# A change to a kernel

A Trainium2 kernel in raw Bass. Each change is traced through the code before it is run; then its result is given, and at the end why.

## The inputs

From the reference program:

~~~python
D_MODEL = 1024
BATCH = 1
SEQ = 1024
DEPTH = 1
NORM_EPS = 1e-6
GLA_HEADS = 4
GLA_DK = 64
GLA_DV = 128
GLA_GATE_RANK = 16
GLA_GATE_TEMP = 16.0
GLA_CHUNK = 64
GLA_KW = GLA_HEADS * GLA_DK
GLA_VW = GLA_HEADS * GLA_DV
HGRN_HEADS = 4
HGRN_DIM = 128
HGRN_CHUNK = 64
HGRN_W = HGRN_HEADS * HGRN_DIM
SSM_D_INNER = D_MODEL
SSM_HEAD_DIM = 64
SSM_HEADS = SSM_D_INNER // SSM_HEAD_DIM
SSM_GROUPS = 4
SSM_STATE = 128
SSM_CONV = 4
SSM_CHUNK = 128
SSM_CONV_DIM = SSM_D_INNER + 2 * SSM_GROUPS * SSM_STATE
N_BRANCHES = 3
MOE_GROUPS = 4
MOE_EXPERTS_PER_GROUP = 8
MOE_EXPERTS = MOE_GROUPS * MOE_EXPERTS_PER_GROUP
MOE_TOP_K = 2
MOE_FF = 512
MOE_BLOCK = 128
IN_SPLITS = (GLA_KW, GLA_KW, GLA_VW, GLA_GATE_RANK, GLA_VW,
             HGRN_W, HGRN_W, HGRN_W, HGRN_W,
             SSM_D_INNER, SSM_CONV_DIM, SSM_HEADS,
             N_BRANCHES * D_MODEL)
kernel_name = "hybrid_gla_hgrn2_ssd_hmoe"
~~~

The reference program's inputs, by name, type and shape:

~~~text
x: float32 [1, 1024, 1024]
norm1_w: float32 [1, 1024]
w_in: float32 [1, 1024, 9760]
gla_gk_up: float32 [1, 16, 256]
gla_gk_bias: float32 [1, 256]
gla_norm_w: float32 [1, 512]
hgrn_lb_logits: float32 [1, 512]
hgrn_norm_w: float32 [1, 512]
ssm_conv_w: float32 [1, 4, 2048]
ssm_conv_b: float32 [1, 2048]
ssm_dt_bias: float32 [1, 16]
ssm_a_log: float32 [1, 16]
ssm_d: float32 [1, 16]
ssm_norm_w: float32 [1, 1024]
w_br_gla: float32 [1, 512, 1024]
w_br_hgrn: float32 [1, 512, 1024]
w_br_ssm: float32 [1, 1024, 1024]
w_out: float32 [1, 1024, 1024]
norm2_w: float32 [1, 1024]
router_group_w: float32 [1, 1024, 4]
router_group_b: float32 [1, 4]
router_expert_w: float32 [1, 1024, 32]
router_expert_b: float32 [1, 32]
moe_w_gate: float32 [1, 32, 1024, 512]
moe_w_up: float32 [1, 32, 1024, 512]
moe_w_down: float32 [1, 32, 512, 1024]
final_norm_w: float32 [1024]
~~~

## The kernel

This version passes the check below. Parts that the changes do not touch are left out, as marked.

~~~python
import math
from contextlib import ExitStack
import numpy as np
import concourse.bass as bass
from concourse import mybir
F32 = mybir.dt.float32
F32R = mybir.dt.float32r
I32 = mybir.dt.int32
U32 = mybir.dt.uint32
U8 = mybir.dt.uint8
ALU = mybir.AluOpType
ACT = mybir.ActivationFunctionType
AX = mybir.AxisListType
P = 128
T = 1024
D = 1024
CH = 128
NCH = T // CH
KT = D // P
EPS = 1e-6
EXP_LN_SET = "natural_log_exp_and_others"
GLA_HEADS, GLA_DK, GLA_DV, GLA_RANK, GLA_TEMP = 4, 64, 128, 16, 16.0
HG_HEADS, HG_DIM = 4, 128
SSM_HEADS, SSM_HD, SSM_GROUPS, SSM_STATE, SSM_CONV = 16, 64, 4, 128, 4
N_GROUPS, PER_GROUP = 4, 8
N_EXPERTS, FF = 32, 512
SLAB = 128
# ... lines 28 to 31 left out
COL = {}
_at = 0
for _name, _w in WIDTHS.items():
    COL[_name] = _at
    _at += _w
IN_W = _at
def semaphores(nc, ctx, older=()):
    made = list(older)
    def clear():
        numbers = sorted(s.num for s in made)
        first = [n for n in numbers if n - 1 not in numbers]
        last = [n for n in numbers if n + 1 not in numbers]
        for a, z in zip(first, last):
# ... lines 45 to 47 left out
    def sem(name):
        made.append(ctx.enter_context(nc.semaphore(name)))
# ... lines 50 to 56 stand in the diff
    def link(self, ins):
        self.n += 1
        ins.then_inc(self.sem, 1)
        self.eng.wait_ge(self.sem, self.base + self.n)
    def turn(self, i, each):
        self.base, self.n = i * each, 0
# ... lines 63 to 69 stand in the diff
    N_CHAIN = 1 + HF_T + GK_T
    N_PAR = 6
    PAIRS = [COL["hf"], COL["hf"] + PAIR, COL["gq"], COL["gk"], FIRST_PAIR]
    QK_T = 2 * PAIR // P
# ... lines 74 to 79 stand in the diff
        v_lo = sb("va_lo", [P, KT, P], F32R)
        xs = [sb(f"xs{b}", [P, T]) for b in range(2)]
# ... lines 82 to 100 left out
        ident0 = sem("ident0")
        ident_ready = sem("ident_ready")
        c_ready = sem("c_ready")
# ... lines 104 to 109 left out
        hi_ready = sem("hi_ready")
# ... lines 111 to 113 left out
        w_loaded = [sem(f"w_loaded{b}") for b in range(2)]
        v_split = sem("v_split")
        w_split = sem("w_split")
        mm_done = sem("mm_done")
# ... lines 118 to 135 left out
        dve_own = sem("dve_own")
        act_own = sem("act_own")
        pool_own = sem("pool_own")
# ... lines 139 to 360 left out
        def _(pe):
            def turn(c):
                pe.wait_ge(xn_ready, c + 1)
                read = c - 1 if c < NCH // 2 else c
                if read > 0:
                    pe.wait_ge(hf_ready, read)
                for k in range(KT):
                    ins = nc.tensor.transpose(turn_ps(c)[:, k * P:(k + 1) * P], x_n[c % 2][:, k * P:(k + 1) * P], ident[:])
                ins.then_inc(xT_ready, 1)
# ... lines 370 to 411 left out
            for g in range(GK_T):
                q = 1 + HF_T + g
                pe.wait_ge(acc_free, q - 2)
                for half in range(2):
                    hs = slice(half * 512, half * 512 + 512)
                    ins = nc.tensor.matmul(acc[q % 3][:, hs], gk_up[:, g * P:(g + 1) * P], glow[:, hs], start=True, stop=True)
# ... lines 418 to 578 stand in the diff
PREFIX, PER_CHUNK = 5, 5
def late_bank(h):
    if h < PREFIX:
        return 7 if h % 2 == 0 else 5
# ... lines 583 to 589 stand in the diff
    NS = NL + 2
# ... lines 591 to 597 left out
    with ExitStack() as ctx:
        sb = lambda name, shape, dt=F32: ctx.enter_context(nc.sbuf_tensor(name, shape, dt))
        sem = semaphores(nc, ctx, stored)
# ... lines 601 to 621 left out
        mask_f = sb("mask_f", [P, HALF])
# ... lines 623 to 628 stand in the diff
        psum = ctx.enter_context(nc.psum_tensor("psum", [P, 8, 512], F32))
        two = lambda n: psum[:, n:n + 2, :].rearrange("p a b -> p (a b)")
        sc_ps = [psum[:, 0, :], psum[:, 1, :]]
        inter_ps, mid_ps, o_ps = two(0), two(2), two(4)
# ... lines 633 to 647 left out
        mask_ready = sem("mask_ready")
# ... lines 649 to 654 stand in the diff
        l_loaded = [sem(f"l_loaded{b}") for b in range(2)]
# ... lines 656 to 705 left out
        passed = sem("passed")
        dve_own = sem("dve_own")
# ... lines 708 to 729 left out
                sp.dma_start(q_in[b][:, 4:8, :], tiles(dr["silu_a"][512:1024], c)).then_inc(qk_loaded[b], 16)
            def load_bc(c):
                sp.dma_start(bc_in[:], tiles(dr["xbc"][1024:2048], c)).then_inc(bc_loaded, 16)
# ... lines 733 to 736 left out
                sp.dma_start(x_in[:], tiles(dr["xbc"][0:1024], c)).then_inc(x_loaded, 16)
            def load_z(c):
                sp.dma_start(z_in[:], tiles(dr["silu_b"][512:1536], c)).then_inc(z_loaded, 16)
# ... lines 740 to 746 left out
                sp.dma_start(g_in[:, 0:4, :], tiles(dr["silu_a"][0:512], c)).then_inc(g_loaded, 16)
                sp.dma_start(g_in[:, 4:8, :], tiles(dr["silu_b"][0:512], c)).then_inc(g_loaded, 16)
# ... lines 749 to 797 left out
        def _(pool):
# ... lines 799 to 801 left out
            for lv, h in enumerate(LEVELS):
# ... lines 803 to 809 left out
                nc.gpsimd.affine_select(out=view, in_=view, compare_op=ALU.is_ge, fill=0.0, base=0,
                                        pattern=[[-2 * h, nb], [0, h]], channel_multiplier=1).then_inc(mask_sem, 1)
                n += 1
                pool.wait_ge(mask_sem, n)
                nc.gpsimd.affine_select(out=view, in_=view, compare_op=ALU.is_ge, fill=0.0, base=h - 1,
                                        pattern=[[2 * h, nb], [0, h]], channel_multiplier=-1).then_inc(mask_sem, 1)
# ... lines 816 to 818 left out
            nc.gpsimd.affine_select(out=tri[:], in_=tri[:], compare_op=ALU.is_ge, fill=0.0, base=0,
# ... lines 820 to 825 stand in the diff
            def late_load(t):
                if t >= 4:
                    act.wait_ge(l_split, t - 3)
                act.dma_start(l_raw[t % 2][:], io["w_gates"][t].rearrange("p (k n) -> p k n", k=KT)).then_inc(l_loaded[t % 2], 16)
# ... lines 830 to 939 left out
        def _(dve):
# ... lines 941 to 950 left out
            own.link(nc.vector.memset(state[:], 0.0))
            own.link(nc.vector.memset(hst[:], 0.0))
            own.link(nc.vector.memset(score[:], 0.0))
            for b in range(2):
                own.link(nc.vector.memset(k_lv[b][:], 0.0))
            for lv in range(NL):
                dve.wait_ge(mask_sem, 3 * lv + 3)
# ... lines 958 to 963 stand in the diff
            def intra_in(c, s):
                dve.wait_ge(intra_ready, 2 * c + s + 1)
                ks = slice(4 * s, 4 * s + 4)
                tt(yt[:, ks, :], ssm_ps.rearrange("p (k t) -> p k t", t=CH), yt[:, ks, :], ALU.add).then_inc(intra_used, 1)
# ... lines 968 to 1135 left out
        def _(pe):
# ... lines 1137 to 1212 left out
            def body(c):
# ... lines 1214 to 1279 left out
                for h, qa, a, r in heads():
                    ins = nc.tensor.matmul(mid_ps[r, a * P:(a + 1) * P], k_in[b][:, a, r], v_in[:, h, :], start=True, stop=True,
                                           skip_group_check=True)
# ... lines 1283 to 1290 left out
                ins.then_inc(ms_ready, 1)
# ... lines 1292 to 1297 stand in the diff
                                          ident[0:2 * SSM_HEADS, 0:2 * SSM_HEADS])
            ins.then_inc(tok_ps_ready, 1)
            fill((PREFIX - 1) * LATE_MM)
            pe.wait_ge(eps_ready, 1)
            pe.wait_ge(dve_own, 5)
            pe.wait_ge(const_ready, 3)
# ... lines 1304 to 1310 left out
GU, DN = 4, 2
# ... lines 1312 to 1316 left out
def merge_and_route(nc, io, dr, ident, w_raw, y_raw, recs, recs_in, kept_sem):
# ... lines 1318 to 1321 left out
    DM = D // P
# ... lines 1323 to 1325 left out
    BATCHES = ((0, 4), (4, 2), (6, 1), (7, 1))
# ... lines 1327 to 1333 stand in the diff
        return 2 <= n - DM < 2 + HC
    def steps_done(s):
        return s + 1 if s < DM + WP else s
    with ExitStack() as ctx:
        sb = lambda name, shape, dt=F32: ctx.enter_context(nc.sbuf_tensor(name, shape, dt))
        sem = semaphores(nc, ctx)
        y_hi, y_lo = sb("y_hi", [P, YK, HT], F32R), sb("y_lo", [P, YK, HT], F32R)
        w_hi = [sb(f"wb_hi{b}", [P, 2048], F32R) for b in range(2)]
        w_lo = [sb(f"wb_lo{b}", [P, 2048], F32R) for b in range(2)]
# ... lines 1343 to 1358 left out
        upper, ones = sb("upper", [P, P]), sb("ones", [P, P])
# ... lines 1360 to 1367 left out
        psum = ctx.enter_context(nc.psum_tensor("mpsum", [P, 8, 512], F32))
# ... lines 1369 to 1383 left out
        w_loaded = [sem(f"w_loaded{b}") for b in range(2)]
# ... lines 1385 to 1394 left out
        mm_done = sem("mm_done")
# ... lines 1396 to 1412 left out
        pool_own = sem("pool_own")
        const_ready = sem("const_ready")
# ... lines 1415 to 1428 left out
        dve_own = sem("dve_own")
# ... lines 1430 to 1437 left out
        first = lambda t: t[:, 0:W0]
# ... lines 1439 to 1532 left out
        def _(pool):
            nc.gpsimd.memset(h2T[:].rearrange("p k t -> p (k t)").bitcast(U32), EMPTY).then_inc(empty_ready, 1)
            nc.gpsimd.iota(it32[:], pattern=[[1, N_EXPERTS]], base=0, channel_multiplier=0, allow_small_or_imprecise_dtypes=True).then_inc(const_ready, 1)
            nc.gpsimd.iota(itg[:], pattern=[[1, N_GROUPS]], base=0, channel_multiplier=0, allow_small_or_imprecise_dtypes=True).then_inc(const_ready, 1)
            nc.gpsimd.iota(grp[:], pattern=[[1, N_GROUPS], [0, PER_GROUP]], base=0, channel_multiplier=0, allow_small_or_imprecise_dtypes=True).then_inc(const_ready, 1)
            nc.gpsimd.iota(tok[:], pattern=[[CH, NCH]], base=0, channel_multiplier=1, allow_small_or_imprecise_dtypes=True).then_inc(const_ready, 1)
            nc.gpsimd.iota(nth[:], pattern=[[0, 1]], base=1, channel_multiplier=1, allow_small_or_imprecise_dtypes=True).then_inc(const_ready, 1)
            nc.gpsimd.memset(ones[:], 1.0).then_inc(const_ready, 1)
            nc.gpsimd.memset(cst[:], EPS).then_inc(const_ready, 1)
# ... lines 1542 to 1548 stand in the diff
                y_piece(pool, p)
# ... lines 1550 to 1980 left out
        sb = lambda name, shape, dt=F32: ctx.enter_context(nc.sbuf_tensor(name, shape, dt))
        sem = semaphores(nc, ctx, [recs_in])
# ... lines 1983 to 2017 left out
        passed = sem("passed")
# ... lines 2019 to 2022 left out
        first = lambda e: e == 0
# ... lines 2024 to 2047 left out
            def body(e, b, turn):
                if not last(e):
                    gate_up(e + 1)
                down(e)
# ... lines 2052 to 2082 left out
            def body(e, b, turn):
                if e + 2 <= LAST:
                    gather(e + 2, b)
                if not first(e):
                    scatter(e - 1, 1 - b, turn - 1 + b)
# ... lines 2088 to 2116 left out
            def rows(e, b):
                act.wait_ge(xT_ready, e + 1)
                wait_past(act, gu_used, GU * e - GU)
                nc.scalar.copy(xT_hi[b][:].rearrange("p k t -> p (k t)"), xT_ps[:]).then_inc(xT_hi_ready, 1)
# ... lines 2121 to 2152 left out
            def rows(e, b):
                dve.wait_ge(xT_hi_ready, e + 1)
                nc.vector.tensor_tensor(xT_lo[b][:].rearrange("p k t -> p (k t)"), xT_ps[:],
                                        xT_hi[b][:].rearrange("p k t -> p (k t)").bitcast(F32), ALU.subtract).then_inc(xT_split, 1)
            def body(e, b, turn):
                if not last(e):
                    for p in range(3):
                        gate_up(e + 1, p)
                dve.wait_ge(silu_ready, e + 1)
                dve.wait_ge(gu_used, GU * e + GU)
                wait_past(dve, hT_ready, e)
                nc.vector.tensor_tensor(hid[:], u_ps[:], sg[:], ALU.mult).then_inc(hid_ready, 1)
                if not last(e):
                    gate_up(e + 1, 3)
                    rows(e + 1, 1 - b)
                for p in range(DN):
                    down(e, p)
                dve.wait_ge(hT_hi_ready, e + 1)
                nc.vector.tensor_tensor(hT_lo[:].rearrange("p k t -> p (k t)"), hT_ps[:],
                                        hT_hi[:].rearrange("p k t -> p (k t)").bitcast(F32), ALU.subtract).then_inc(hT_split, 1)
# ... lines 2173 to 2180 left out
            def rows(e, b, turn):
                pe.wait_ge(gathered[b], 16 * turn + 16)
                wait_past(pe, xT_split, e)
                for k in range(KT):
                    ins = nc.tensor.transpose(xT_ps[:, k * P:(k + 1) * P], xe[b][:, k * P:(k + 1) * P], ident[:])
                ins.then_inc(xT_ready, 1)
# ... lines 2187 to 2231 left out
        sb = lambda name, shape, dt=F32: ctx.enter_context(nc.sbuf_tensor(name, shape, dt))
        sem = semaphores(nc, ctx)
# ... lines 2234 to 2246 left out
        w_in = sem("w_in")
# ... lines 2248 to 2260 left out
        passed = sem("passed")
        block = ctx.enter_context(nc.Block())
        def slabs(eng, body, ahead=None, behind=None):
# ... lines 2264 to 2280 left out
            def body(n, place, expert):
                sp.wait_ge(slab_done, n + 1)
                one = bass.ds(expert, 1)
                sp.dma_start(rec[:].unsqueeze(1), dr["table"].rearrange("(s e) w -> s e w", e=N_EXPERTS)[bass.ds(place, SLAB), one, :])\
                    .then_inc(rec_in, 16)
                for w, p in ((wg, 0), (wu, GU // 2), (wdn, GU)):
                    sp.dma_start(w[:].rearrange("p k f -> p (k f)").rearrange("p (a m) -> p a m", a=2),
                                 io["moe"][one, p:p + 2].rearrange("o a p m -> p (o a) m")).then_inc(w_in, 16)
# ... lines 2289 to 2293 left out
            def body(n, place, expert):
                pool.wait_ge(rec_in, 16 * n + 16)
                pool.sem_inc(passed, 1)
                pool.indirect_dma_start(out=xe[:], out_offset=None, in_=dr["h2"],
                                        in_offset=bass.IndirectOffsetOnAxis(ap=rec[:, 0:1], axis=0),
                                        bounds_check=T - 1, oob_is_err=False).then_inc(gathered, 16)
                pool.wait_ge(y_ready, n + 1)
                pool.sem_inc(passed, 1)
                pool.indirect_dma_start(out=dr["pairs"], out_offset=bass.IndirectOffsetOnAxis(ap=rec[:, 1:2], axis=0),
                                        in_=ye[:], in_offset=None, bounds_check=2 * T - 1, oob_is_err=False)\
                    .then_inc(scattered, 16)
                pool.wait_ge(scattered, 16 * n + 16)
                pool.sem_inc(slab_done, 1)
# ... lines 2307 to 2317 left out
            def body(n, place, expert):
                act.wait_ge(xT_ready, n + 1)
                nc.scalar.copy(xT[:].rearrange("p k t -> p (k t)"), xT_ps[:]).then_inc(xT_sb, 1)
                act.wait_ge(gu_done, n + 1)
                nc.scalar.activation(sg[:], g_ps[:], ACT.Silu).then_inc(silu_ready, 1)
                act.wait_ge(hT_ready, n + 1)
                nc.scalar.copy(hT[:].rearrange("p k t -> p (k t)"), hT_ps[:]).then_inc(hT_sb, 1)
# ... lines 2325 to 2327 left out
            def body(n, place, expert):
                dve.wait_ge(silu_ready, n + 1)
                nc.vector.tensor_tensor(hid[:], u_ps[:], sg[:], ALU.mult).then_inc(hid_ready, 1)
                dve.wait_ge(d_done, n + 1)
                nc.vector.tensor_tensor(ye[:], y_ps[:], rec[:, 2:3].bitcast(F32).to_broadcast([P, D]), ALU.mult).then_inc(y_ready, 1)
# ... lines 2333 to 2357 left out
def finish(nc, out, ident, x2, final_w, pairs, pairs_in, kept_sems):
    ON_PE = (2, 3, 5, 6)
    with ExitStack() as ctx:
        sb = lambda name, shape, dt=F32: ctx.enter_context(nc.sbuf_tensor(name, shape, dt))
        sem = semaphores(nc, ctx, kept_sems)
# ... lines 2363 to 2365 left out
        both = [ctx.enter_context(nc.psum_tensor(f"both{b}", [P, D], F32)) for b in range(len(ON_PE))]
        c_ready = sem("c_ready")
# ... lines 2368 to 2371 left out
        stored = sem("stored")
        dve_own = sem("dve_own")
# ... lines 2374 to 2423 left out
def build(nc, io, out):
    dr = {name: nc.dram_tensor(f"s_{name}", shape, dt).ap() for name, shape, dt in (
# ... lines 2426 to 2435 left out
        ("x2", [T, D], F32), ("h2", [T, D], F32),
        ("table", [N_EXPERTS * T, 4], U32),
        ("work", [16, 2], I32),
# ... lines 2439 to 2457 stand in the diff
        recs_in = ctx.enter_context(nc.semaphore("recs_in"))
        kept_sems = []
        def kept_sem(name):
            kept_sems.append(ctx.enter_context(nc.semaphore(name)))
# ... lines 2462 to 2469 left out
        todo = ctx.enter_context(nc.sbuf_tensor("todo", [1, 2 * 16], I32, side="right"))
        pairs = [t[:].rearrange("p k f -> p (k f)").rearrange("p (a d) -> p a d", a=2) for t in gu_raw]
# ... lines 2472 to 2482 left out
        e, rows, cols = w.shape
# ... lines 2484 to 2489 left out
    w_in = layer["w_in"]
# ... lines 2491 to 2495 left out
    io = {name: nc.dram_tensor(name, a.shape, mybir.dt.from_np(a.dtype), kind="ExternalInput").ap() for name, a in layer.items()}
# ... lines 2497 to 2500 left out
~~~

## The check

Each version is built for the chip and then run in the instruction-level simulator with its race detector on. The run must end, and the outputs must be finite and agree with the reference within bounds. A version can fail by a data race, a semaphore race, a deadlock, NaN or inf, wrong values, a read of memory that it has not written, or a refusal by the build. The simulator fills memory that was never written with NaN and refuses most reads of bytes that still belong to an earlier tile.

## Change 1, to the kernel above

~~~diff
--- before.py
+++ after.py
@@ -50,7 +50,7 @@
         return made[-1]
     return sem
 PAIR = 256
-FIRST_PAIR = COL["gr"]
+FIRST_PAIR = COL["gv"]
 class Chain:
     def __init__(self, eng, sem):
         self.eng, self.sem, self.base, self.n = eng, sem, 0, 0
@@ -63,7 +63,7 @@
 def wait_past(eng, sem, value):
     if not isinstance(value, int) or value > 0:
         eng.wait_ge(sem, value)
-def norm1_and_decays(nc, io, dr, ident, h_hi, h_lo, w_raw, w_hi, w_lo, x_n, qk_stored):
+def norm1_and_decays(nc, io, dr, h_hi, h_lo, w_raw, w_hi, w_lo, x_n, qk_stored):
     HF_T = WIDTHS["hf"] // P
     GK_T = GLA_HEADS * GLA_DK // P
     DT = 32
@@ -74,6 +74,7 @@
     with ExitStack() as ctx:
         sb = lambda name, shape, dt=F32: ctx.enter_context(nc.sbuf_tensor(name, shape, dt))
         sem = semaphores(nc, ctx)
+        ident = sb("ident1", [P, P])
         h_f = [sb(f"h_f{b}", [P, KT, CH]) for b in range(2)]
         v_raw = sb("va_raw", [P, KT, P])
         v_hi = sb("va_hi", [P, KT, P], F32R)
@@ -418,161 +419,381 @@
                 ins.then_inc(mm_done, 1)
             for i in range(QK_T // 2):
                 pair(HF_T // 2 + i, N_CHAIN + 2 * i)
-PROJECT_STORES = 11
-def project(nc, io, dr, h_hi, h_lo, w_raw, w_hi, w_lo, l_raw, l_hi, l_lo, qk_stored, stored):
-    HEAD = [(FIRST_PAIR, "silu", dr["silu_a"][0:PAIR]), (FIRST_PAIR + PAIR, "silu", dr["silu_a"][PAIR:2 * PAIR])]
-    LOOPS = [(COL["hq"], 2, "silu", dr["silu_a"][512:1024]),
-             (COL["hg"], 6, "silu", dr["silu_b"]),
-             (COL["sxbc"], 8, "conv", dr["xbc"]),
-             (COL["gv"], 2, "tokens", dr["v"][:, 0:512]),
-             (COL["hi"], 2, "tokens", dr["v"][:, 512:1024])]
+PROJECT_STORES = 20
+def project(nc, io, dr, h_hi, h_lo, w_raw, w_hi, w_lo, rows_kept, l_raw, l_hi, l_lo, qk_stored, stored):
+    TOKENS = [(COL["gv"], dr["v"][:, 0:PAIR]), (COL["gv"] + PAIR, dr["v"][:, PAIR:2 * PAIR]),
+              (COL["hi"], dr["v"][:, 512:512 + PAIR]), (COL["hi"] + PAIR, dr["v"][:, 512 + PAIR:1024])]
+    ahead = lambda i, col, dram: [(col + n * PAIR, dram[n * PAIR:(n + 1) * PAIR]) for n in range(i)]
+    SILU = ahead(2, COL["gr"], dr["silu_a"][0:512]) + ahead(2, COL["hq"], dr["silu_a"][512:1024]) + ahead(6, COL["hg"], dr["silu_b"])
+    CONV = ahead(8, COL["sxbc"], dr["xbc"])
+    N = len(SILU) + len(CONV)
+    is_conv = lambda n: 0 <= n < 2 * len(CONV) and n % 2 == 1
+    STEPS = [CONV[n // 2] if is_conv(n) else SILU[n // 2 if n < 2 * len(CONV) else n - len(CONV)] for n in range(N)]
+    HEAD = 2
+    COLS = [TOKENS[0], TOKENS[1]] + STEPS + [TOKENS[2], TOKENS[3]]
     PAD = SSM_CONV - 1
     TAPS = SSM_CONV + 1
-    assert len(HEAD) + sum(n for _, n, _, _ in LOOPS) == 2 * PROJECT_STORES
+    G = 7
+    KH = KT // 2
+    S = 512
+    FRONT = 4
+    assert 2 * PROJECT_STORES == len(TOKENS) + 2 * N
     with ExitStack() as ctx:
         sb = lambda name, shape, dt=F32: ctx.enter_context(nc.sbuf_tensor(name, shape, dt))
         sem = semaphores(nc, ctx, qk_stored)
-        out = [sb(f"out{b}", [P, 2 * T]) for b in range(2)]
-        u = [sb(f"u{b}", [P, 2, T + PAD]) for b in range(2)]
-        tap = sb("tap", [P, 2, T])
-        taps = [sb(f"taps{b}", [P, 2, TAPS]) for b in range(2)]
+        whole = lambda ap: ap.rearrange("p b k n -> p (b k n)")
+        tiled = lambda ap: whole(ap).rearrange("p (k t) -> p k t", t=S)
+        out = [whole(l_raw), sb("out1", [P, 2 * T])[:]]
+        th = [sb(f"th{i}", [P, KH, S], F32R) for i in range(3)] + [tiled(l_hi)]
+        tl = [sb(f"tl{i}", [P, KH, S], F32R) for i in range(3)] + [tiled(l_lo)]
+        u = [rows_kept[:, 0:T + PAD], sb("u1", [P, T + PAD])[:]]
+        sum_w = rows_kept[:, T + 8:T + 8 + S].rearrange("p (k m) -> p k m", m=P)
+        taps = rows_kept[:, T + 8 + S:T + 8 + S + 4 * TAPS].rearrange("p (a k) -> p a k", k=TAPS)
+        rings = [w.rearrange("p b k n -> p (b k n)") for w in (w_hi, w_lo)]
+        slot_hi, slot_lo = ([r[:, i * S:(i + 1) * S].rearrange("p (k m) -> p k m", m=P) for i in range(G)] for r in rings)
+        t_raw = [out[1][:, i * S:(i + 1) * S] for i in range(4)]
+        f = [rows_kept[:, i * S:(i + 1) * S] for i in range(4)]
         ps = [ctx.enter_context(nc.psum_tensor(f"ps{b}", [P, 2 * T], F32)) for b in range(2)]
-        w_loaded = [sem(f"w_loaded{b}") for b in range(2)]
+        X, Y, Z = ([ps[b][:, i * S:(i + 1) * S] for b in range(2)] for i in range(3))
+        raw_loaded = [sem(f"raw_loaded{b}") for b in range(2)]
         taps_loaded = [sem(f"taps_loaded{b}") for b in range(2)]
+        t_ready = sem("t_ready")
+        t_hi_ready = sem("t_hi_ready")
+        t_split = sem("t_split")
+        tok_hi_ready = sem("tok_hi_ready")
+        tok_split = sem("tok_split")
+        tok_done = sem("tok_done")
+        tok_read = sem("tok_read")
+        s_ready = sem("s_ready")
         hi_ready = sem("hi_ready")
         split_ready = sem("split_ready")
-        mm_done = sem("mm_done")
+        prepared = sem("prepared")
+        group_done = sem("group_done")
+        snap_ready = sem("snap_ready")
+        c_ready = sem("c_ready")
+        x_read = sem("x_read")
         out_ready = sem("out_ready")
         pad_ready = sem("pad_ready")
-        u_ready = sem("u_ready")
+        tap_ready = sem("tap_ready")
         conv_ready = sem("conv_ready")
-        passed = sem("passed")
+        conv_sent = sem("conv_sent")
         late_loaded = sem("late_loaded")
         late_hi_ready = sem("late_hi_ready")
         dve_own = sem("dve_own")
         block = ctx.enter_context(nc.Block())
-        def steps(eng, body):
-            for t, (col, kind, dram) in enumerate(HEAD):
-                body(t, t % 2, 0, t // 2, col, kind, dram)
-            t0 = len(HEAD)
-            for col, n, kind, dram in LOOPS:
-                with eng.Fori(0, n // 2) as i:
-                    for b in range(2):
-                        body(2 * i + (t0 + b), b, 2 * i + b, i + t0 // 2, col, kind, dram)
-                t0 += n
-        def early(t, n):
-            return isinstance(t, int) and t < n
+        def block_of(n, i, j):
+            return w_raw[:, n % 2, j * KH:(j + 1) * KH, i * P:(i + 1) * P]
+        def source(n, g):
+            return (block_of(n, 0, 0), sum_w, sum_w, block_of(n, 0, 1), block_of(n, 1, 0), block_of(n, 0, 1), block_of(n, 1, 1))[g]
+        row = lambda n, a: out[n % 2][:, a * T:(a + 1) * T]
+        def place(n, a, half):
+            at = half * S
+            return u[a][:, PAD + at:PAD + at + S] if is_conv(n) else row(n, a)[:, at:at + S]
+        def row_free(eng, n):
+            eng.wait_ge(stored[n % 2], 16 + 32 * (n // 2))
+        convs = lambda n: n // 2
+        tap_col = lambda n, a, k: taps[:, convs(n) % 2 * 2 + a, k:k + 1]
         @block.sync
         def _(sp):
-            def body(t, b, j, turn, col, kind, dram):
-                if not early(t, 2):
-                    wait_past(sp, split_ready, t - 2)
-                if not early(t, 1):
-                    sp.dma_start(w_raw[b][:], io["w_in"][:, bass.ds(j * PAIR + col, PAIR)]
-                                 .rearrange("(k p) n -> p k n", p=P)).then_inc(w_loaded[b], 16)
-                if kind == "conv":
-                    sp.wait_ge(out_ready, t - 1)
-                    sp.dma_start(taps[b][:], io["taps"][bass.ds(j * PAIR, PAIR), :]
-                                 .rearrange("(a p) k -> p a k", p=P)).then_inc(taps_loaded[b], 16)
-            steps(sp, body)
+            for t in range(1, len(COLS)):
+                if t >= 3:
+                    sp.wait_ge(prepared, t - 2)
+                sp.dma_start(w_raw[:, t % 2], io["w_in"][:, COLS[t][0]:COLS[t][0] + PAIR]
+                             .rearrange("(k p) n -> p k n", p=P)).then_inc(raw_loaded[t % 2], 16)
+                n = t - HEAD
+                if is_conv(n):
+                    if convs(n) >= 2:
+                        sp.wait_ge(conv_sent, 2 * convs(n) - 2)
+                    q = convs(n)
+                    sp.dma_start(taps[:, q % 2 * 2:q % 2 * 2 + 2, :], io["taps"][q * PAIR:(q + 1) * PAIR, :]
+                                 .rearrange("(a p) k -> p a k", p=P)).then_inc(taps_loaded[q % 2], 16)
+        def loaded(eng, t):
+            eng.wait_ge(raw_loaded[t % 2], 16 * ((t + 1) // 2))
         @block.gpsimd
         def _(pool):
-            def body(t, b, j, turn, col, kind, dram):
-                if early(t, 1):
-                    return
-                wait_past(pool, w_loaded[b], 16 * turn + 16 * b)
-                if not early(t, 2):
-                    pool.wait_ge(mm_done, t - 1)
-                pool.sem_inc(passed, 1)
-                nc.gpsimd.tensor_copy(w_hi[b][:], w_raw[b][:]).then_inc(hi_ready, 1)
-                pool.wait_ge(hi_ready, t)
-                nc.gpsimd.tensor_tensor(w_lo[b][:], w_raw[b][:], w_hi[b][:].bitcast(F32), ALU.subtract).then_inc(split_ready, 1)
-            steps(pool, body)
             pool.wait_ge(late_loaded, 32)
             for b in range(2):
-                nc.gpsimd.tensor_copy(l_hi[b][:], l_raw[b][:]).then_inc(late_hi_ready, 1)
+                nc.gpsimd.tensor_copy(l_hi[:, b], l_raw[:, b]).then_inc(late_hi_ready, 1)
                 pool.wait_ge(late_hi_ready, b + 1)
-                nc.gpsimd.tensor_tensor(l_lo[b][:], l_raw[b][:], l_hi[b][:].bitcast(F32), ALU.subtract)
+                nc.gpsimd.tensor_tensor(l_lo[:, b], l_raw[:, b], l_hi[:, b].bitcast(F32), ALU.subtract)
         @block.scalar
         def _(act):
             nc.scalar.preload_act_table(ACT.Silu)
+            def tokens_hi(t, i):
+                loaded(act, t)
+                nc.scalar.copy(w_hi[:, t % 2], w_raw[:, t % 2]).then_inc(tok_hi_ready, 1)
+            def tokens_out(t, i):
+                b = t % 2
+                act.wait_ge(tok_done, i + 1)
+                if i == 1:
+                    act.wait_ge(t_split, 4 * KH)
+                if i >= 2:
+                    act.wait_ge(stored[b], 16 + 32 * (N // 2))
+                nc.scalar.activation(out[b], ps[b][:], ACT.Copy).then_inc(tok_read, 1)
+                act.wait_ge(tok_read, i + 1)
+                act.dma_start(TOKENS[i][1].rearrange("(c p) n -> p c n", p=P),
+                              out[b].rearrange("p (c n) -> p c n", n=PAIR)).then_inc(stored[b], 16)
+            def rows_hi(k):
+                for i in range(4):
+                    act.wait_ge(t_ready, 4 * k + i + 1)
+                    nc.scalar.copy(th[i][:, k, :], t_raw[i]).then_inc(t_hi_ready, 1)
+            def upper(n, g):
+                if n >= N:
+                    return
+                if n:
+                    act.wait_ge(group_done, G * (n - 1) + g + 1)
+                else:
+                    act.wait_ge(tok_done, 1 if g < FRONT else 2)
+                if g in (1, 2, 4, 5):
+                    act.wait_ge(s_ready, 4 * n + (1, 2, 4, 5).index(g) + 1)
+                else:
+                    loaded(act, n + HEAD)
+                nc.scalar.copy(slot_hi[g], source(n, g)).then_inc(hi_ready, 1)
+            def send(n, a):
+                act.wait_ge(out_ready, 2 * n + a + 1)
+                act.dma_start(STEPS[n][1][a * P:(a + 1) * P, :], row(n, a)).then_inc(stored[n % 2], 16)
+            def conv_first(n, a):
+                act.wait_ge(taps_loaded[convs(n) % 2], 16 * (convs(n) // 2 + 1))
+                if a == 0:
+                    act.wait_ge(c_ready, 3 * n + 3)
+                    row_free(act, n)
+                else:
+                    act.wait_ge(x_read, n + 1)
+                nc.scalar.activation(row(n, a), u[a][:, 0:T], ACT.Copy, scale=tap_col(n, a, 0)).then_inc(tap_ready, 1)
+            def conv_out(n, a):
+                act.wait_ge(conv_ready, 2 * convs(n) + a + 1)
+                nc.scalar.activation(row(n, a), row(n, a), ACT.Silu, bias=tap_col(n, a, SSM_CONV)).then_inc(out_ready, 1)
+                send(n, a)
+                act.sem_inc(conv_sent, 1)
+            def step(n):
+                b, before = n % 2, is_conv(n - 1)
+                act.wait_ge(group_done, G * n + 1)
+                if is_conv(n):
+                    if convs(n):
+                        act.wait_ge(conv_ready, 2 * convs(n))
+                else:
+                    row_free(act, n)
+                nc.scalar.copy(place(n, 0, 0), X[b]).then_inc(snap_ready, 1)
+                upper(n + 1, 0)
+                act.wait_ge(group_done, G * n + 2)
+                nc.scalar.copy(place(n, 1, 1), Y[b]).then_inc(snap_ready, 1)
+                upper(n + 1, 1)
+                act.wait_ge(group_done, G * n + 3)
+                nc.scalar.copy(place(n, 0, 1), X[b]).then_inc(snap_ready, 1)
+                for g in (2, 3, 4):
+                    upper(n + 1, g)
+                if before:
+                    conv_out(n - 1, 0)
+                upper(n + 1, 5)
+                if not is_conv(n):
+                    act.wait_ge(c_ready, 3 * n + 3)
+                    nc.scalar.activation(row(n, 0), row(n, 0), ACT.Silu).then_inc(out_ready, 1)
+                    send(n, 0)
+                act.wait_ge(group_done, G * n + 7)
+                if is_conv(n):
+                    nc.scalar.copy(place(n, 1, 0), X[b]).then_inc(x_read, 1)
+                else:
+                    nc.scalar.activation(place(n, 1, 0), X[b], ACT.Silu).then_inc(x_read, 1)
+                upper(n + 1, 6)
+                if is_conv(n):
+                    conv_first(n, 0)
+                    conv_first(n, 1)
+                else:
+                    nc.scalar.activation(place(n, 1, 1), place(n, 1, 1), ACT.Silu).then_inc(out_ready, 1)
+                    act.wait_ge(x_read, n + 1)
+                    send(n, 1)
+                if before:
+                    conv_out(n - 1, 1)
+            tokens_hi(1, 0)
+            rows_hi(0)
+            rows_hi(1)
+            tokens_out(0, 0)
+            rows_hi(2)
+            rows_hi(3)
+            for g in range(FRONT):
+                upper(0, g)
+            tokens_out(1, 1)
+            for g in range(FRONT, G):
+                upper(0, g)
+            for n in range(N):
+                step(n)
+            tokens_hi(N + HEAD, 2)
+            act.wait_ge(c_ready, 3 * N)
+            tokens_hi(N + HEAD + 1, 3)
+            tokens_out(N + HEAD, 2)
+            act.wait_ge(stored[0], 16 * PROJECT_STORES)
             for b in range(2):
-                act.dma_start(l_raw[b][:], io["w_gates"][b].rearrange("p (k n) -> p k n", k=KT)).then_inc(late_loaded, 16)
-            act.wait_ge(pad_ready, 1)
-            def body(t, b, j, turn, col, kind, dram):
-                act.wait_ge(mm_done, t + 1)
-                if kind == "conv":
-                    nc.scalar.copy(u[b][:, :, PAD:PAD + T], ps[b][:].rearrange("p (a t) -> p a t", t=T)).then_inc(u_ready, 1)
-                    act.wait_ge(conv_ready, j + 1)
-                if not early(t, 2):
-                    act.wait_ge(stored[b], 16 * turn)
-                if kind == "conv":
-                    for a in range(2):
-                        ins = nc.scalar.activation(out[b][:, a * T:(a + 1) * T], tap[:, a, :], ACT.Silu,
-                                                   bias=taps[b][:, a, SSM_CONV:TAPS])
-                else:
-                    ins = nc.scalar.activation(out[b][:], ps[b][:], ACT.Silu if kind == "silu" else ACT.Copy)
-                ins.then_inc(out_ready, 1)
-                act.wait_ge(out_ready, t + 1)
-                if kind == "tokens":
-                    act.dma_start(dram[:, bass.ds(j * PAIR, PAIR)].rearrange("(c p) n -> p c n", p=P),
-                                  out[b][:].rearrange("p (c n) -> p c n", n=PAIR)).then_inc(stored[b], 16)
-                else:
-                    act.dma_start(dram[bass.ds(j * PAIR, PAIR), :].rearrange("(a p) t -> p a t", p=P),
-                                  out[b][:].rearrange("p (a t) -> p a t", t=T)).then_inc(stored[b], 16)
-            steps(act, body)
-            for b in range(2):
-                act.wait_ge(qk_stored[b], 16 * 2)
+                act.dma_start(l_raw[:, b], io["w_gates"][b].rearrange("p (k n) -> p k n", k=KT)).then_inc(late_loaded, 16)
+            tokens_out(N + HEAD + 1, 3)
         @block.vector
         def _(dve):
             own = Chain(dve, dve_own)
-            nc.vector.memset(u[0][:, :, 0:PAD], 0.0)
-            nc.vector.memset(u[1][:, :, 0:PAD], 0.0).then_inc(pad_ready, 1)
-            dve.wait_ge(pad_ready, 1)
-            pairs, t0 = [(n, sum(m for _, m, _, _ in LOOPS[:q])) for q, (_, n, kind, _) in enumerate(LOOPS) if kind == "conv"][0]
-            t0 += len(HEAD)
-            with dve.Fori(0, pairs // 2) as i:
-                own.turn(i, 2 * 2 * (SSM_CONV - 1))
-                for b in range(2):
-                    j = 2 * i + b
-                    dve.wait_ge(u_ready, j + 1)
-                    dve.wait_ge(taps_loaded[b], 16 * i + 16)
-                    dve.wait_ge(out_ready, j + t0)
-                    for k in range(SSM_CONV):
-                        for a in range(2):
-                            if k == 0:
-                                ins = nc.vector.tensor_scalar(tap[:, a, :], u[b][:, a, 0:T], taps[b][:, a, 0:1], None, ALU.mult)
-                            else:
-                                ins = nc.vector.scalar_tensor_tensor(tap[:, a, :], u[b][:, a, k:k + T], taps[b][:, a, k:k + 1],
-                                                                     tap[:, a, :], ALU.mult, ALU.add)
-                            if k < SSM_CONV - 1:
-                                own.link(ins) if a == 1 else ins.then_inc(own.sem, 1)
-                                own.n += a == 0
+            tt = nc.vector.tensor_tensor
+            def rows_split(k):
+                for i in range(4):
+                    dve.wait_ge(t_hi_ready, 4 * k + i + 1)
+                    tt(tl[i][:, k, :], t_raw[i], th[i][:, k, :].bitcast(F32), ALU.subtract).then_inc(t_split, 1)
+            def rows(k):
+                for j in range(2):
+                    for l in range(2):
+                        kk, hs = j * KH + k, slice(l * S, (l + 1) * S)
+                        own.link(tt(f[2 * j + l], h_hi[:, kk, hs].bitcast(F32), h_lo[:, kk, hs].bitcast(F32), ALU.add))
+                if k:
+                    dve.wait_ge(t_split, 4 * k)
+                tt(t_raw[0], f[1], f[0], ALU.subtract).then_inc(t_ready, 1)
+                dve.wait_ge(t_ready, 4 * k + 1)
+                tt(t_raw[1], f[3], t_raw[0], ALU.subtract).then_inc(t_ready, 1)
+                dve.wait_ge(t_ready, 4 * k + 2)
+                tt(t_raw[2], f[3], f[1], ALU.subtract).then_inc(t_ready, 1)
+                tt(t_raw[3], f[2], t_raw[1], ALU.subtract).then_inc(t_ready, 1)
+                dve.wait_ge(t_ready, 4 * k + 4)
+            def tokens_split(t, i):
+                dve.wait_ge(tok_hi_ready, i + 1)
+                tt(w_lo[:, t % 2], w_raw[:, t % 2], w_hi[:, t % 2].bitcast(F32), ALU.subtract).then_inc(tok_split, 1)
+                dve.wait_ge(tok_split, i + 1)
+                dve.sem_inc(prepared, 1)
+            def summed(n, i):
+                if n >= N:
+                    return
+                if i == 0:
+                    loaded(dve, n + HEAD)
+                    if n:
+                        dve.wait_ge(split_ready, G * n)
+                    tt(sum_w, block_of(n, 1, 0), block_of(n, 1, 1), ALU.add).then_inc(s_ready, 1)
+                elif i == 1:
+                    dve.wait_ge(split_ready, G * n + 2)
+                    tt(sum_w, sum_w, block_of(n, 0, 0), ALU.subtract).then_inc(s_ready, 1)
+                elif i == 2:
+                    dve.wait_ge(s_ready, 4 * n + 2)
+                    tt(block_of(n, 1, 0), block_of(n, 0, 0), block_of(n, 1, 0), ALU.subtract).then_inc(s_ready, 1)
+                else:
+                    dve.wait_ge(split_ready, G * n + 4)
+                    tt(block_of(n, 0, 1), block_of(n, 0, 1), sum_w, ALU.subtract).then_inc(s_ready, 1)
+            def lower(n, g):
+                if n >= N:
+                    return
+                dve.wait_ge(hi_ready, G * n + g + 1)
+                ins = tt(slot_lo[g], source(n, g), slot_hi[g].bitcast(F32), ALU.subtract).then_inc(split_ready, 1)
+                if g == G - 1:
+                    dve.wait_ge(split_ready, G * n + G)
+                    dve.sem_inc(prepared, 1)
+            def added(n, i):
+                b = n % 2
+                dve.wait_ge(group_done, G * n + (4, 5, 6)[i])
+                dve.wait_ge(snap_ready, 3 * n + (1, 2, 3)[i])
+                bank, a, half = ((Z, 0, 0), (X, 1, 1), (Y, 0, 1))[i]
+                tt(place(n, a, half), bank[b], place(n, a, half), ALU.add).then_inc(c_ready, 1)
+            def tap(n, a, k):
+                if not is_conv(n):
+                    return
+                if k == 1:
+                    dve.wait_ge(tap_ready, 2 * convs(n) + a + 1)
+                    if a == 0:
+                        dve.wait_ge(c_ready, 3 * n + 3)
+                    else:
+                        dve.wait_ge(x_read, n + 1)
+                ins = nc.vector.scalar_tensor_tensor(row(n, a), u[a][:, k:k + T], tap_col(n, a, k), row(n, a),
+                                                     ALU.mult, ALU.add)
+                if k < SSM_CONV - 1:
+                    own.link(ins)
+                else:
                     ins.then_inc(conv_ready, 1)
+            def step(n):
+                m = n + 1
+                summed(m, 0)
+                tap(n - 1, 0, 1)
+                lower(m, 0)
+                tap(n - 1, 0, 2)
+                lower(m, 1)
+                summed(m, 1)
+                tap(n - 1, 0, 3)
+                lower(m, 2)
+                summed(m, 2)
+                tap(n - 1, 1, 1)
+                added(n, 0)
+                lower(m, 3)
+                tap(n - 1, 1, 2)
+                added(n, 1)
+                summed(m, 3)
+                lower(m, 4)
+                tap(n - 1, 1, 3)
+                added(n, 2)
+                lower(m, 5)
+                lower(m, 6)
+            for b in range(2):
+                dve.wait_ge(qk_stored[b], 16 * 2)
+            rows(0)
+            tokens_split(1, 0)
+            rows_split(0)
+            for k in range(1, KH):
+                rows(k)
+                rows_split(k)
+            for a in range(2):
+                nc.vector.memset(u[a][:, 0:PAD], 0.0).then_inc(pad_ready, 1)
+            dve.wait_ge(pad_ready, 2)
+            summed(0, 0)
+            lower(0, 0)
+            lower(0, 1)
+            summed(0, 1)
+            lower(0, 2)
+            summed(0, 2)
+            lower(0, 3)
+            summed(0, 3)
+            for g in range(FRONT, G):
+                lower(0, g)
+            for n in range(N):
+                step(n)
+            tokens_split(N + HEAD, 1)
+            tokens_split(N + HEAD + 1, 2)
         @block.tensor
         def _(pe):
-            def body(t, b, j, turn, col, kind, dram):
-                wait_past(pe, split_ready, t)
-                if not early(t, 2):
-                    pe.wait_ge(out_ready, t - 1)
-                hi, lo = w_hi[b], w_lo[b]
-                parts = ((hi, h_hi), (hi, h_lo), (lo, h_hi))
-                if kind == "tokens":
-                    for c in range(NCH):
-                        for k in range(KT):
-                            for n, (w, h) in enumerate(parts):
-                                ins = nc.tensor.matmul(ps[b][:, c * PAIR:(c + 1) * PAIR], h[:, k, c * CH:(c + 1) * CH], w[:, k, :],
-                                                       start=k == 0 and n == 0, stop=k == KT - 1 and n == 2)
-                else:
-                    for a in range(2):
-                        for k in range(KT):
-                            for n, (w, h) in enumerate(parts):
-                                for half in range(2):
-                                    ins = nc.tensor.matmul(ps[b][:, a * T + half * 512:a * T + half * 512 + 512],
-                                                           w[:, k, a * P:(a + 1) * P], h[:, k, half * 512:half * 512 + 512],
-                                                           start=k == 0 and n == 0, stop=k == KT - 1 and n == 2)
-                ins.then_inc(mm_done, 1)
-            steps(pe, body)
+            def tokens(t, i):
+                b = t % 2
+                if i:
+                    pe.wait_ge(tok_split, i)
+                if i >= 2:
+                    pe.wait_ge(x_read, N - 3 + i)
+                    pe.wait_ge(c_ready, 3 * (N - 3 + i))
+                parts = ((w_hi[:, b], h_hi), (w_hi[:, b], h_lo), (w_lo[:, b], h_hi))
+                for c in range(NCH):
+                    for k in range(KT):
+                        for n, (w, h) in enumerate(parts):
+                            ins = nc.tensor.matmul(ps[b][:, c * PAIR:(c + 1) * PAIR], h[:, k, c * CH:(c + 1) * CH], w[:, k, :],
+                                                   start=k == 0 and n == 0, stop=k == KT - 1 and n == 2)
+                ins.then_inc(tok_done, 1)
+            def rows_of(j, l):
+                return [h[:, j * KH:(j + 1) * KH, l * S:(l + 1) * S] for h in (h_hi, h_lo)]
+            def step(n):
+                b = n % 2
+                moving = (rows_of(0, 0), (th[0], tl[0]), (th[1], tl[1]), rows_of(1, 0), (th[2], tl[2]), rows_of(1, 1), (th[3], tl[3]))
+                for g, (bank, first) in enumerate(((X, True), (Y, True), (X, False), (Z, True), (X, False), (Y, False), (X, False))):
+                    pe.wait_ge(split_ready, G * n + g + 1)
+                    if g == 0:
+                        if n < 2:
+                            pe.wait_ge(tok_read, n + 1)
+                        else:
+                            pe.wait_ge(x_read, n - 1)
+                            pe.wait_ge(c_ready, 3 * (n - 2) + 3)
+                    if n == 0 and g == 1:
+                        pe.wait_ge(t_split, 4 * KH)
+                    if g == 2:
+                        pe.wait_ge(snap_ready, 3 * n + 1)
+                    if g == 4:
+                        pe.wait_ge(snap_ready, 3 * n + 3)
+                    if g == 6:
+                        pe.wait_ge(c_ready, 3 * n + 2)
+                    hi, lo = moving[g]
+                    for k in range(KH):
+                        for q, (w, h) in enumerate(((slot_hi[g], hi), (slot_hi[g], lo), (slot_lo[g], hi))):
+                            ins = nc.tensor.matmul(bank[b], w[:, k, :], h[:, k, :], start=first and k == 0 and q == 0,
+                                                   stop=k == KH - 1 and q == 2, skip_group_check=True)
+                    ins.then_inc(group_done, 1)
+            tokens(0, 0)
+            tokens(1, 1)
+            for n in range(N):
+                step(n)
+            tokens(N + HEAD, 2)
+            tokens(N + HEAD + 1, 3)
 LATE_T = WIDTHS["gates"] // P
 LATE_H = 2 * LATE_T
 LATE_MM = 3 * KT
@@ -583,7 +804,7 @@
     if h > PREFIX + PER_CHUNK * NCH:
         return 7 if (h - PREFIX - PER_CHUNK * NCH) % 2 == 0 else 0
     return 7
-def mixers(nc, io, dr, ident, h_hi, h_lo, l_raw, l_hi, l_lo, stored):
+def mixers(nc, io, dr, h_hi, h_lo, l_raw, l_hi, l_lo, stored):
     LEVELS = [64 >> n for n in range(7)]
     NL = len(LEVELS)
     NE = NL + 1
@@ -623,6 +844,7 @@
         mask = many(NL, "mask", [P, NH * HALF], U8)
         mask_d = sb("mask_d", [P, 4 * CH], U8)
         tri = sb("tri", [P, CH])
+        ident = sb("ident_m", [P, P])
         mean_a, mean_b = sb("mean_a", [P, P]), sb("mean_b", [P, P])
         eps = sb("eps", [P, 1])
         nw, nw_s, d_col = sb("nw", [P, NH]), sb("nw_s", [P, 8]), sb("d_col", [P, 8])
@@ -649,6 +871,8 @@
         q_zeroed = sem("q_zeroed")
         zeroed = sem("zeroed")
         const_ready = sem("const_ready")
+        ident0 = sem("ident0")
+        ident_ready = sem("ident_ready")
         eps_ready = sem("eps_ready")
         tok_ps_ready = sem("tok_ps_ready")
         tok_ready = sem("tok_ready")
@@ -820,6 +1044,10 @@
                                     pattern=[[1, CH]], channel_multiplier=-1).then_inc(const_ready, 1)
             nc.gpsimd.memset(mean_a[:], 1.0 / GLA_DV).then_inc(const_ready, 1)
             nc.gpsimd.memset(mean_b[:], 1.0 / 256).then_inc(const_ready, 1)
+            nc.gpsimd.memset(ident[:], 0.0).then_inc(ident0, 1)
+            pool.wait_ge(ident0, 1)
+            nc.gpsimd.affine_select(out=ident[:], in_=ident[:], compare_op=ALU.not_equal, fill=1.0, base=0,
+                                    pattern=[[-1, P]], channel_multiplier=1).then_inc(ident_ready, 1)
         @block.scalar
         def _(act):
             nc.scalar.preload_act_table_set(EXP_LN_SET)
@@ -958,6 +1186,7 @@
                 nc.vector.tensor_copy(mask[lv][:].rearrange("p (a h) -> p a h", h=HALF),
                                       mask_f[:].unsqueeze(1).to_broadcast([P, NH, HALF])).then_inc(mask_ready, 1)
             dve.wait_ge(mask_ready, NL)
+            dve.wait_ge(ident_ready, 1)
             own.link(nc.vector.tensor_copy(mask_d[:].rearrange("p (a h) -> p a h", h=CH),
                                            ident[:].unsqueeze(1).to_broadcast([P, 4, CH])))
             dve.wait_ge(const_ready, 3)
@@ -1292,6 +1521,7 @@
                 fill(SLOT)
             fill(LATE_MM)
             pe.wait_ge(tok_loaded, 32)
+            pe.wait_ge(ident_ready, 1)
             staged = flat(yt[:])
             for c in range(NCH):
                 ins = nc.tensor.transpose(ssm_ps[:, c * 2 * SSM_HEADS:(c + 1) * 2 * SSM_HEADS], staged[0:2 * SSM_HEADS, c * CH:(c + 1) * CH],
@@ -1327,7 +1557,7 @@
     NL = N_GROUPS + N_EXPERTS
     BIG = 3e38
     N_PAR = 6
-    N_CONST = 10
+    N_CONST = 11
     def step_of(n):
         return n if n < DM else n + WP
     def beside(n):
@@ -1542,7 +1772,10 @@
             nc.gpsimd.memset(rec[:], 0).then_inc(const_ready, 1)
             nc.gpsimd.memset(ohp[:, 0, :], 0.0).then_inc(const_ready, 1)
             nc.gpsimd.memset(upper[:], 1.0).then_inc(pool_own, 1)
-            pool.wait_ge(pool_own, 1)
+            nc.gpsimd.memset(ident[:], 0.0).then_inc(pool_own, 1)
+            pool.wait_ge(pool_own, 2)
+            nc.gpsimd.affine_select(out=ident[:], in_=ident[:], compare_op=ALU.not_equal, fill=1.0, base=0,
+                                    pattern=[[-1, P]], channel_multiplier=1).then_inc(const_ready, 1)
             nc.gpsimd.affine_select(out=upper[:], in_=upper[:], compare_op=ALU.is_gt, fill=0.0, base=0,
                                     pattern=[[1, P]], channel_multiplier=-1).then_inc(const_ready, 1)
             for p in range(PIECES, 2 * PIECES):
@@ -2439,19 +2672,21 @@
         ("pairs", [2 * T, D], F32))}
     with ExitStack() as ctx:
         ctx.enter_context(nc.allow_non_contiguous_dma(reason="small parameters, one element for a partition"))
-        ident = ctx.enter_context(nc.sbuf_tensor("ident", [P, P], F32))
         with ExitStack() as front:
             h_hi, h_lo = (front.enter_context(nc.sbuf_tensor(n, [P, KT, T], F32R)) for n in ("h_hi", "h_lo"))
             with ExitStack() as pairs:
-                two = lambda name, dt: [pairs.enter_context(nc.sbuf_tensor(f"{name}{b}", [P, KT, PAIR], dt)) for b in range(2)]
+                two = lambda name, dt: pairs.enter_context(nc.sbuf_tensor(name, [P, 2, KT, PAIR], dt))
                 w_parts = two("w_raw", F32), two("w_hi", F32R), two("w_lo", F32R)
-                x_n = [pairs.enter_context(nc.sbuf_tensor(f"x_n{b}", [P, D], F32)) for b in range(2)]
+                rows_kept = pairs.enter_context(nc.sbuf_tensor("rows_kept", [P, 2 * T], F32))
+                x_n = [rows_kept[:, b * D:(b + 1) * D] for b in range(2)]
                 qk_stored, stored = ([ctx.enter_context(nc.semaphore(f"{n}{b}")) for b in range(2)] for n in ("qk_stored", "stored"))
-                norm1_and_decays(nc, io, dr, ident, h_hi, h_lo, *w_parts, x_n, qk_stored)
-                late_parts = [[front.enter_context(nc.sbuf_tensor(f"{n}{b}", [P, KT, P], dt, side="right")) for b in range(2)]
+                norm1_and_decays(nc, io, dr, h_hi, h_lo, *([w[:, b] for b in range(2)] for w in w_parts), x_n, qk_stored)
+                late_parts = [front.enter_context(nc.sbuf_tensor(n, [P, 2, KT, P], dt, side="right"))
                               for n, dt in (("l_raw", F32), ("l_hi", F32R), ("l_lo", F32R))]
-                project(nc, io, dr, h_hi, h_lo, *w_parts, *late_parts, qk_stored, stored)
-            mixers(nc, io, dr, ident, h_hi, h_lo, *late_parts, stored)
+                project(nc, io, dr, h_hi, h_lo, *(w[:] for w in w_parts), rows_kept, *(l[:] for l in late_parts), qk_stored, stored)
+            l_raw, l_hi, l_lo = ([l[:, b] for b in range(2)] for l in late_parts)
+            mixers(nc, io, dr, h_hi, h_lo, l_raw, l_hi, l_lo, stored)
+        ident = ctx.enter_context(nc.sbuf_tensor("ident", [P, P], F32))
         many = lambda n, name, shape: [ctx.enter_context(nc.sbuf_tensor(f"{name}{b}", shape, F32, side="right")) for b in range(n)]
         dn_raw, gate_raw = many(DN, "dn_raw", [P, DK, D]), many(AHEAD, "gate_raw", [P, GK, FF])
         recs = ctx.enter_context(nc.sbuf_tensor("recs", [P, N_EXPERTS, 4], U32, side="right"))
~~~

### Trace

1. The diff, hunk by hunk.
 - `FIRST_PAIR` becomes `COL["gv"]`, and norm1 owns `ident1`.
 - `project` is rewritten. A seven-product scheme runs on banks X, Y, Z of `ps[b]`. Weight slots live in `w_hi`/`w_lo`. `f`, `u[0]`, `sum_w` and `taps` are views of `rows_kept`, `t_raw` is in `out1`, and `th[3]`, `tl[3]`, `out[0]` are in the late buffers. New semaphores include `prepared`, `group_done`, `snap_ready`, `c_ready`, `conv_sent`.
 - `mixers` gets `ident_m` with `ident0` and `ident_ready`.
 - `merge_and_route` builds `ident` and sets `N_CONST = 11`.
 - `build` makes joined tensors, `rows_kept` of 2T columns, and a later `ident`.

2. Is the algebra right? Write A_ij for `block_of(n, i, j)`, and B11, B12, B21, B22 for `f[0..3]`. `summed` yields S1 = A21+A22, S2 = S1−A11, S3 = A11−A21 and S4 = A12−S2. `rows` yields T1 = B12−B11, T2 = B22−T1, T3 = B22−B12 and T4 = B21−T2. Bank X collects A11·B11, S2·T2, S3·T3 and A22·T4, which is C21. Place (0,0) is A11·B11 plus Z, with Z = A12·B21. Place (1,1) is S1·T1 plus X after g4. Place (0,1) is X after g2 plus Y, with Y = S1·T1 + S4·B22. All four quadrants are the Winograd form.

3. PSUM access. X, Y and Z are each 512 fp32, one bank. The first snapshot of X is closed against g2 by `pe.wait_ge(snap_ready, 3 * n + 1)`. The second is closed against g4 by `3 * n + 3`, which also covers Y before g5. DVE reads X after g4, and g6 waits `c_ready, 3 * n + 2`. Reuse two steps later waits `x_read, n - 1` and `c_ready, 3 * (n - 2) + 3`; at n=2 these are 1 and 3. Only the first group in a bank has start, so the bits stay set for the later ones. No two engines meet in a bank.

4. Weight slots. Seven slots of 512 use 3584 of 4096 columns. Token pair 0 holds columns 0 to 2047, slots 0 to 3; pair 1 holds the rest. `act.wait_ge(tok_done, 1 if g < FRONT else 2)` with FRONT=4 matches this. For n>0, `group_done, G * (n - 1) + g + 1` frees each slot; for n=1, g=0 that is 1, and for n=17, g=6 it is 119, each the previous use.

5. Raw weights and stores. The load for t=3 waits `prepared` 1, from `tokens_split(1, 0)`; t=4 waits 2, from step 0. Each covers the last user of its half. `raw_loaded` targets are 16 at t=1 and t=2, 32 at t=3. N = 10+8 = 18, so buffer 0 gets 9·2 row stores plus 2 token stores, 20, equal to `PROJECT_STORES`.

6. Space at `project`. Bytes per partition: `h_hi`/`h_lo` 65536, weights 49152, `rows_kept` 8192, late parts 24576, `out1` 8192, three `th` and three `tl` 49152, `u1` 4108. The total is 208908, against about 208 KiB. The printed allocations fit with about 3,900 bytes left.

7. The views of `rows_kept`, in columns. `f[i]` is i·512 to i·512+511, so `f[2]` is 1024–1535 and `f[3]` is 1536–2047. `u[0]` is 0–1026. `sum_w` starts at T+8 = 1032 and ends at 1543. `taps` starts at T+8+S = 1544 and has 4·5 = 20 columns, 1544–1563. So `taps` lies wholly inside `f[3]`, and the first pair's half, `taps[:, 0:2, :]`, is columns 1544–1553. `sum_w` and the pads of `u[0]` are written by DVE after its last `rows`, whose operations are waited. Does the same hold for `taps`, which a DMA writes?

8. The first taps load. On SP, t=1 and t=2 have no wait. At t=3 the wait is `sp.wait_ge(prepared, t - 2)`, value 1. Then the weight DMA is issued. n = 1, and `is_conv(1)` is true because 1 < 16 and it is odd. `convs(1)` is 0, so the `conv_sent` wait is skipped. The DMA into `taps[:, 0:2, :]` goes out at once, behind `prepared` ≥ 1 only.

9. Who raises `prepared` to 1? DVE runs `rows(0)`, `tokens_split(1, 0)`, `rows_split(0)`, then `rows(k)` and `rows_split(k)` for k=1,2,3. `tokens_split` does `dve.sem_inc(prepared, 1)` before `rows(1)`. After it, `rows(1)`, `rows(2)` and `rows(3)` each write `f[3]` with `own.link(tt(f[2 * j + l], ...))` at j=1, l=1, and read it for `t_raw[1]` and `t_raw[2]`. Those writes cover columns 1544–1553.

10. Can some other edge order them? In the later rows DVE waits only `dve_own`, `t_split`, `t_ready` and `t_hi_ready`. The last comes from ACT's `rows_hi`, which waits `t_ready`, with `tokens_out(0, 0)` between, which waits `tok_done` from PE. None of these depends on `taps_loaded`. SP waits for nothing DVE posts after `prepared` 1. ACT waits `taps_loaded[0]` first in `conv_first(1, 0)`, after the fact. So the DMA write and three rounds of DVE writes and reads of the same bytes are unordered. The w_raw DMA ahead of it on SP does not help: the Trainium skill's DMA page has data complete only at the full semaphore count, and such a DMA orders nothing on DVE anyway.

11. What a given schedule does. If the taps land before `rows(3)`, `f[3]` overwrites them and the convolution of pair 0 uses sums of the hidden rows. If they land between a write of `f[3]` and its read, T2 and T3 are wrong in ten columns. In every schedule the accesses are concurrent in the ordering graph.

12. Later taps loads. q=1 is at t=5 behind `prepared` 3, raised by step 1's `lower(1, 6)`, after all `rows`. q=2 waits `conv_sent` 2, both rows of pair 0. These close; only q=0 is exposed.

13. The constants. `merge_and_route` raises `const_ready` by five iotas, `ones`, `cst`, `rec`, `ohp`, `ident` and `upper`: 11, equal to `N_CONST`. In `mixers`, DVE and PE both wait `ident_ready` 1 before the printed reads. Other waits on `pool_own` are in left-out lines.

14. Weighing. The arithmetic, banks, slots and counts hold. The fault found is the overlap of `taps` with `f[3]`, with `prepared` ≥ 1 as the only gate; it occurs early in `project`, on every schedule. Possible wrong values would be a consequence seen only later. The forecast is that the race detector reports the taps DMA against the vector writes or reads of `f[3]`.

Verdict before the run: it fails with a data race (chance of passing: 4 in 100).

### Result

The version failed with a data race.

~~~text
RaceCondition: Single-core race (core 0)
WRITE(rows_kept) without proper synchronization with prior op WRITE(rows_kept) that updates taps_loaded0 to 16, but this WRITE only waited on taps_loaded0 >= 0. The prior op is SDMA packets on HWDGE queue of SP (qSPDynamicHW) engines 0,1,2,3,4,5,6,7,8,9,10,11,12,13,14,15 (#34 on engine 0).
Prior Instruction I-1024 :  SP DMACopy out=[dt.float32@rows_kept_set+1544:[[2048, 128], [5, 2], [1, 5]]] in=[dt.float32@taps_set:[[5, 128], [640, 2], [1, 5]]] queue=qSPDynamicHW mode=Copy oob_is_err=True cce_op=AluOpType.bypass single_packet=False ant_dge_precooked=True  update:S[taps_loaded0]+=16
Current Instruction I-1939 : DVE TensorTensor wait:S[dve_own]>=7 out=[dt.float32@rows_kept_set+1536:[[2048, 128], [1, 512]]] in=[dt.float32@h_hi_set+5632:[[8192, 128], [1, 512]], dt.float32@h_lo_set+5632:[[8192, 128], [1, 512]]] op=AluOpType.add  update:S[dve_own]++1
~~~

## Trying a fix

Step 9 found it: I-1024 is the first taps load, from column 1544, and I-1939 is a DVE write of `f[3]`, from column 1536. The load must follow the last `rows`. `t_ready` reaches `4 * KH` only after every use of `f`, without moving `taps`.

~~~diff
--- before.py
+++ after.py
@@ -503,4 +503,6 @@
                 n = t - HEAD
                 if is_conv(n):
+                    if convs(n) == 0:
+                        sp.wait_ge(t_ready, 4 * KH)
                     if convs(n) >= 2:
                         sp.wait_ge(conv_sent, 2 * convs(n) - 2)
@@ -551,5 +553,5 @@
                 nc.scalar.copy(slot_hi[g], source(n, g)).then_inc(hi_ready, 1)
             def send(n, a):
-                act.wait_ge(out_ready, 2 * n + a + 1)
+                act.wait_ge(out_ready, 2 * n + a + 1 + 2 * a * is_conv(n) - is_conv(n - 1))
                 act.dma_start(STEPS[n][1][a * P:(a + 1) * P, :], row(n, a)).then_inc(stored[n % 2], 16)
             def conv_first(n, a):
~~~

`rows` needs nothing that SP sends after `prepared` 1, so the new wait closes no cycle. The race hid a deadlock: in step 2, `conv_out(1, 0)` and the SiLU bring `out_ready` to 4, but `send(2, 0)` waits for 5. Rows leave in the order (n-1,0), (n,0), (n,1), (n-1,1); the second edit counts 2n-1, 2n, 2n+1, 2n+2. Space is unchanged. Left-out waits in `mixers` remain a risk, but passing is likelier. Chance of passing: 74 in 100.

The patched version passed the check.

The run confirms that the race is gone and the schedule ends; the patched version was not run on a chip. The patch cures the fault. It gives up only the overlap of the first taps load with `rows(1)` to `rows(3)`: the t=4 load behind it waits for `prepared` 2, raised later still. The hang that the forecast read from the code was never run, and neither hunk was tested alone.

## Why change 1 failed

The rule comes from the code and the message: a DMA write over bytes that another engine still writes and reads needs a wait behind the last of those uses. Before the change `taps` were two tensors of their own, so no scratch of DVE shared their bytes.

A chip is exposed too: the Trainium skill's DMA page makes the completion semaphore the sign of landed data, and DVE never waits for it here, so taps or sums can be overwritten.

The second fault, read from the code and not run, has its own rule: a counted target must be at least the count that the needed increment brings, and at most the count that increments not held back by the wait can bring. Here `send` follows the increment it needs on the same engine, so the two bounds meet. ACT alone raises `out_ready` and would itself stand at the unmet wait. The old formula also errs the other way: `send(1, 1)` asks for 4 where its own SiLU brings the count to 6, so that store would not wait for its row. Before the change each step raised `out_ready` once, in step order, so `t + 1` was exact.

The trace in hindsight. Steps 7 to 10 decided it: the column overlap, the early `prepared` and the missing `taps_loaded` edge. The message shows the overlap and the missing edge; the early `prepared` is read from the code.

Step 12 takes `conv_sent` 2 to mean that both rows of pair 0 are finished. That needs the corrected targets, because with the old one `send(1, 1)` does not wait for the SiLU that reads the taps as its bias. It also misses that the wait is never met: `conv_out(1, 1)` comes after `send(2, 0)`, so `conv_sent` stays at 1 and the load at t=7 is never released.

Step 14 is false in "The arithmetic, banks, slots and counts hold": at `send(2, 0)` the target is 5 and the count 4. No step tested `out_ready`; the patched version corrects the target.

Step 13 left other `pool_own` waits to unprinted lines; the patched version passed with them as they are.

To carry over. When a buffer becomes a view of a region used earlier as scratch, check that the first load into it is ordered behind the last scratch use, not only behind an earlier milestone. When output order is interleaved, recount formula-based semaphore targets in issue order.
